# A change to a kernel

A Trainium2 kernel in Tile. Each change is traced through the code before it is run; then its result is given, and at the end why.

## The inputs

From the reference program:

~~~python
D_MODEL = 1024
BATCH = 1
SEQ = 1024
DEPTH = 2
N_EVEN = (DEPTH + 1) // 2
N_ODD = DEPTH // 2
LRU_WIDTH = D_MODEL // 2
LRU_HEADS = 8
LRU_HEAD_DIM = LRU_WIDTH // LRU_HEADS
LRU_CONV = 4
LRU_C = 8.0
LRU_MIN_RAD = 0.9
LRU_MAX_RAD = 0.999
SC_WIDTH = D_MODEL // 2
SC_CONV = 3
EVEN_IN = 2 * LRU_WIDTH + 3 * SC_WIDTH
SGU_WIDTH = D_MODEL // 2
SGU_HEADS = 8
SGU_HEAD_DIM = SGU_WIDTH // SGU_HEADS
CHUNK = 128
FOX_HEADS = 8
FOX_HEAD_DIM = 64
FOX_WIDTH = FOX_HEADS * FOX_HEAD_DIM
Q_BLOCK = 128
ODD_IN = 2 * SGU_WIDTH + 3 * FOX_WIDTH + FOX_HEADS
D_FF = 2816
FFN_CONV = 3
EPS = 1e-6
kernel_name = "hybrid_rglru_shortconv_sgu_fox_block"
_drawn_inputs = setup_inputs
def setup_inputs(seed: int = 0) -> dict:
    key = jax.random.key(seed)
    ks = jax.random.split(key, 32)
    f32 = jnp.float32
    def dense(k, shape, fan_in):
        return jax.random.normal(k, shape, f32) * fan_in ** -0.5
    def gain(k, shape):
        return 1.0 + 0.05 * jax.random.normal(k, shape, f32)
    def bias(k, shape):
        return 0.1 * jax.random.normal(k, shape, f32)
    a_c = jax.random.uniform(ks[9], (N_EVEN, LRU_WIDTH), f32, LRU_MIN_RAD, LRU_MAX_RAD)
    s_base = a_c ** (1.0 / LRU_C)
    lru_lambda = jnp.log(s_base) - jnp.log1p(-s_base)
    return {
        "x": jax.random.normal(ks[0], (BATCH, SEQ, D_MODEL), f32),
        "mix0_norm": gain(ks[1], (N_EVEN, D_MODEL)),
        "mix0_w_in": dense(ks[2], (N_EVEN, D_MODEL, EVEN_IN), D_MODEL),
        "lru_conv_w": dense(ks[3], (N_EVEN, LRU_CONV, LRU_WIDTH), LRU_CONV),
        "lru_conv_b": bias(ks[4], (N_EVEN, LRU_WIDTH)),
        "lru_wa": dense(ks[5], (N_EVEN, LRU_HEADS, LRU_HEAD_DIM, LRU_HEAD_DIM), LRU_HEAD_DIM),
        "lru_ba": bias(ks[6], (N_EVEN, LRU_WIDTH)),
        "lru_wx": dense(ks[7], (N_EVEN, LRU_HEADS, LRU_HEAD_DIM, LRU_HEAD_DIM), LRU_HEAD_DIM),
        "lru_bx": bias(ks[8], (N_EVEN, LRU_WIDTH)),
        "lru_lambda": lru_lambda,
        "sconv_w": dense(ks[10], (N_EVEN, SC_CONV, SC_WIDTH), SC_CONV),
        "sconv_b": bias(ks[11], (N_EVEN, SC_WIDTH)),
        "mix0_w_out": dense(ks[12], (N_EVEN, LRU_WIDTH + SC_WIDTH, D_MODEL), LRU_WIDTH + SC_WIDTH),
        "mix1_norm": gain(ks[13], (N_ODD, D_MODEL)),
        "mix1_w_in": dense(ks[14], (N_ODD, D_MODEL, ODD_IN), D_MODEL),
        "sgu_norm": gain(ks[15], (N_ODD, SGU_WIDTH)),
        "sgu_w": dense(ks[16], (N_ODD, SGU_HEADS, CHUNK, CHUNK), CHUNK),
        "sgu_b": 1.0 + bias(ks[17], (N_ODD, SGU_HEADS, CHUNK)),
        "fox_bf": bias(ks[18], (N_ODD, FOX_HEADS)),
        "mix1_w_out": dense(ks[19], (N_ODD, SGU_WIDTH + FOX_WIDTH, D_MODEL), SGU_WIDTH + FOX_WIDTH),
        "ffn_norm": gain(ks[20], (DEPTH, D_MODEL)),
        "ffn_up": dense(ks[21], (DEPTH, D_MODEL, 2 * D_FF), D_MODEL),
        "ffn_conv_w": dense(ks[22], (DEPTH, FFN_CONV, 2 * D_FF), FFN_CONV),
        "ffn_conv_b": bias(ks[23], (DEPTH, 2 * D_FF)),
        "ffn_down": dense(ks[24], (DEPTH, D_FF, D_MODEL), D_FF),
        "final_norm": gain(ks[25], (D_MODEL,)),
    }
def setup_inputs(seed=0):
    import zlib
    import numpy as np
    out = dict(_drawn_inputs(seed))
    spreads = {}
    factors = {'lru_ba': 6.802, 'lru_bx': 4.326, 'sgu_norm': 5.299, 'fox_bf': 4.769}
    for name, (base, spread) in spreads.items():
        noise = np.random.default_rng([zlib.crc32(name.encode()), seed]).standard_normal(out[name].shape)
        drawn = base * np.exp(spread * noise) if base else spread * noise
        out[name] = __import__('jax').numpy.asarray(drawn.astype(out[name].dtype))
    for name, factor in factors.items():
        out[name] = (out[name] * factor).astype(out[name].dtype)
    return out
~~~

## The kernel

This version passes the check below. Parts that the changes do not touch are left out, as marked.

~~~python
from contextlib import ExitStack
import concourse.bass as bass
import concourse.tile as tile
from concourse import mybir
from concourse.masks import make_identity
from concourse._compat import with_exitstack
F32 = mybir.dt.float32
F32R = mybir.dt.float32r
AF = mybir.ActivationFunctionType
ALU = mybir.AluOpType
AX = mybir.AxisListType
PSUM = bass.MemoryType.PSUM
DRAM = bass.MemoryType.DRAM
P = 128
T = 1024
H = 512
D = 1024
DC = 8
NH = 8
HD = 64
DFF = 2816
NF = DFF // P
EPS = 1e-6
LRU_C = 8.0
GROUPS = [3] * 6 + [4]
HALF = (slice(0, H), slice(H, T))
START = [(a[0], int(a[1])) for a in "r0 r1 s0 r2 s1 p0 r3 s2 p1 s3 p2 w0 p3".split()]
A_STEPS = ((), (0,), (1,), (2,), (3,), (4,), (5,), (6, 7))
def run(*gens):
    for g in gens:
        for _ in g:
            pass
def weave(main, n_main, fill, n_fill):
    done = 0
    for i, _ in enumerate(main):
        while done * n_main < (i + 1) * n_fill:
            if next(fill, 0) is None:
                done += 1
            else:
                done = n_fill
    run(fill)
class Weights:
    def __init__(self, nc, pool, plan):
        self.nc, self.pool, self.plan = nc, pool, plan
        self.raw, self.ready = [], []
        self.n_dma = self.n_conv = self.n_get = 0
    def _dma(self):
        while self.n_dma < min(self.n_conv + 3, len(self.plan)):
            key, ap = self.plan[self.n_dma]
            k, m = ap.shape[1], ap.shape[2]
            w = self.pool.tile([P, DC, P], F32, tag="wst", bufs=3, name=f"wst{self.n_dma}")
            self.nc.sync.dma_start(w[:, :k, :m], ap)
            self.raw.append((w, k, m))
            self.n_dma += 1
    def ahead(self, depth=3, eng=None):
        self._dma()
        while self.n_conv < min(self.n_get + depth, len(self.plan)):
            w, k, m = self.raw[self.n_conv]
            wh = self.pool.tile([P, DC, P], F32R, tag="wh", bufs=3, name=f"wh{self.n_conv}")
            wl = self.pool.tile([P, DC, P], F32R, tag="wl", bufs=3, name=f"wl{self.n_conv}")
            self.nc.scalar.copy(wh[:, :k, :m], w[:, :k, :m])
            (eng or self.nc.vector).tensor_tensor(
                wl[:, :k, :m], w[:, :k, :m], wh[:, :k, :m].bitcast(F32), op=ALU.subtract)
            self.ready.append((wh, wl))
            self.n_conv += 1
            self._dma()
    def get(self, key):
        assert self.plan[self.n_get][0] == key, (self.plan[self.n_get][0], key)
        self.ahead()
        r = self.ready[self.n_get]
        self.n_get += 1
        return r
@with_exitstack
def trunk(ctx: ExitStack, tc: tile.TileContext, x, mix0_norm, mix0_w_in, lru_conv_w, lru_conv_b,
# ... lines 75 to 81 left out
    def win(w, c0):
        return w[0, :, c0:c0 + P].rearrange("(k p) m -> p k m", p=P)
# ... lines 84 to 92 left out
        def up(f):
            for nm, off in (("g", 0), ("v", DFF)):
                c0 = off + f * P
                plan.append((f"{ly}{nm}{f}",
                             ffn_up[ly, :, c0:c0 + P].rearrange("(k p) m -> p k m", p=P)))
        def dn(h, f0, n):
            for oc in range(DC):
                plan.append((f"{ly}d{h}{f0}{oc}",
                             ffn_down[ly, f0 * P:(f0 + n) * P, oc * P:(oc + 1) * P]
                             .rearrange("(k p) m -> p k m", p=P)))
# ... lines 103 to 121 left out
        def p_sgu(c):
            plan.append((f"1g{c}", win(mix1_w_in, 512 + c * P)))
            plan.append((f"1u{c}", win(mix1_w_in, c * P)))
        def p_qkv(c):
            for i, nm in enumerate("qkv"):
                plan.append((f"1{nm}{c}", win(mix1_w_in, 1024 + 512 * i + c * P)))
# ... lines 128 to 137 left out
    cp = ctx.enter_context(tc.tile_pool(name="const", bufs=1))
    wpool = ctx.enter_context(tc.tile_pool(name="wp", bufs=1))
    tmp = ctx.enter_context(tc.tile_pool(name="tmp", bufs=1))
    big = ctx.enter_context(tc.tile_pool(name="big", bufs=2, space=PSUM))
    dram = ctx.enter_context(tc.tile_pool(name="dr", bufs=1, space=DRAM))
    W = Weights(nc, wpool, plan)
    def t4(name):
        return tmp.tile([P, T], F32, tag="t4", bufs=4, name=name)
    def t2(name):
        return tmp.tile([P, H], F32, tag="t2", bufs=4, name=name)
    def pbig(name):
        return big.tile([P, T], F32, tag="big", name=name)
    sml = {}
    def open_sml(name):
        sml["cm"] = tc.tile_pool(name=f"sml{name}", bufs=4, space=PSUM)
        sml["p"] = sml["cm"].__enter__()
    def close_sml():
        sml["cm"].__exit__(None, None, None)
    open_sml("a")
    def psml(name):
        return sml["p"].tile([P, H], F32, tag="sml", name=name)
    eps = cp.tile([P, 1], F32, name="eps")
    dve.memset(eps, EPS)
    junk = cp.tile([P, 1], F32, name="junk")
    act.activation(junk, eps, AF.Abs_reciprocal_sqrt)
    ident = cp.tile([P, P], F32, name="ident")
    make_identity(nc, ident)
    ones = cp.tile([P, P], F32, name="ones")
    pool.memset(ones, 1.0 / D)
    def load_rows(name, groups):
        n = sum(r for _, r in groups)
        raw = tmp.tile([P, P], F32, tag="praw", bufs=2, name=f"raw_{name}")
        at, offs = 0, []
        for ap, r in groups:
            nc.sync.dma_start(raw[at:at + r, :], ap)
            offs.append(at)
            at += r
        t = cp.tile([P, n], F32, name=f"par_{name}")
        return t, offs, raw, n
    def turn_rows(t, offs, raw, n):
        ps = psml("pt")
        pe.transpose(ps[:, :n], raw[:n, :], ident[:n, :n])
        dve.tensor_copy(t, ps[:, :n])
        return t
    def r1(ap):
        return ap.rearrange("a (c p) -> (a c) p", p=P)
    AH = cp.tile([P, DC, T], F32R, name="AH")
    AL = cp.tile([P, DC, T], F32R, name="AL")
    st = {"hT": None, "pool": None}
    def open_h(name):
        st["pool"] = tc.tile_pool(name=f"h_{name}", bufs=1, side="right")
        p = st["pool"].__enter__()
        st["hT"] = p.tile([P, DC, T], F32, name=f"hT_{name}")
    def close_h():
        st["pool"].__exit__(None, None, None)
        st["hT"] = None
    hdr = dram.tile([P, DC, T], F32, name="hdr")
    class Norm:
        def __init__(self, half, gcol, name):
            self.h, self.gcol, self.name = half, gcol, f"{name}{half}"
            self.hT = st["hT"]
            self.ss = None
        def sq(self, c):
            s = HALF[self.h]
            t = self.ss = (t2(f"ss_{self.name}") if c == 0 else self.ss)
            if c == 0:
                act.activation(t, self.hT[:, c, s], AF.Square)
            else:
                q = t2(f"sq_{self.name}{c}")
                act.activation(q, self.hT[:, c, s], AF.Square)
                dve.tensor_tensor(t, t, q, op=ALU.add)
        def rstd(self):
            ps = psml(f"ms_{self.name}")
            pe.matmul(ps, ones, self.ss, start=True, stop=True)
            r0, q = t2(f"r0_{self.name}"), t2(f"q_{self.name}")
            act.activation(r0, ps, AF.Abs_reciprocal_sqrt, bias=eps)
            dve.scalar_tensor_tensor(q, ps, EPS, r0, op0=ALU.add, op1=ALU.mult)
            dve.scalar_tensor_tensor(q, q, -0.5, r0, op0=ALU.mult, op1=ALU.mult)
            dve.scalar_tensor_tensor(r0, q, 1.5, r0, op0=ALU.add, op1=ALU.mult)
            self.r = r0
        def chunk(self, c):
            s = HALF[self.h]
            y = t2(f"y_{self.name}{c}")
            dve.scalar_tensor_tensor(y, self.hT[:, c, s], self.gcol(c), self.r,
                                     op0=ALU.mult, op1=ALU.mult)
            split(AH[:, c, s], AL[:, c, s], y, pool if c % 2 else dve)
        def rest(self):
            self.rstd()
            for c in range(DC):
                self.chunk(c)
    def rsqrt_set():
        act.activation(junk, eps, AF.Abs_reciprocal_sqrt)
    def split(h, l, src, eng=None):
        act.copy(h, src)
        (eng or dve).tensor_tensor(l, src, h.bitcast(F32), op=ALU.subtract)
    def proj_half(ps, w, s, hook=None):
        wh, wl = w
        for k in range(DC):
            for i, (a, b) in enumerate(((wh, AH), (wh, AL), (wl, AH))):
                pe.matmul(ps, a[:, k], b[:, k, s], start=(k == 0 and i == 0),
                          stop=(k == DC - 1 and i == 2))
            if k == 3 and hook is not None:
                hook()
    def proj(key):
        w = W.get(key)
        ps = pbig(key)
        for s in HALF:
            proj_half(ps[:, s], w, s)
        return ps
    def proj_two(k1, k2, hook=None, between=None):
        w1, w2 = W.get(k1), W.get(k2)
        p1, p2 = pbig(k1), pbig(k2)
        for h, s in enumerate(HALF):
            for p_, w in ((p1, w1), (p2, w2)):
                proj_half(p_[:, s], w, s, hook)
                hook = None
            if h == 0 and between is not None:
                between()
        return p1, p2
    def conv(dst, src, taps, bias):
        n = len(taps)
        act.activation(dst, src, AF.Identity, scale=taps[n - 1], bias=bias)
        for j in range(n - 2, -1, -1):
            dl = n - 1 - j
            dve.scalar_tensor_tensor(dst[:, dl:], src[:, :T - dl], taps[j], dst[:, dl:],
                                     op0=ALU.mult, op1=ALU.add)
    def cols(t, off, n=1):
        return lambda c: t[:, off + c:off + c + 1]
    order = [s for s in ("mix0", "ffn0", "mix1", "ffn1") if s in stages] + ["fin"]
    sp_cm = tc.tile_pool(name="start", bufs=1)
    spl = sp_cm.__enter__()
    g0 = spl.tile([P, D], F32, name="g0")
    xs_, last = [], {}
    class Start:
        def __init__(self, half):
            self.h = half
            self.ss = spl.tile([P, 4, 4], F32, name=f"sss{half}")
        def load(self, tt):
            xt = spl.tile([P, D], F32, tag="x", bufs=5, name=f"x{tt}")
            nc.sync.dma_start(xt, x[tt * P:(tt + 1) * P, :])
            xs_.append(xt)
        def root(self, tt):
            y = t4(f"xn{tt}")
            sm = self.ss[:, tt % 4]
            v, r, q = sm[:, 1:2], sm[:, 2:3], sm[:, 3:4]
            act.activation(y, xs_[tt], AF.Square, accum_out=sm[:, 0:1])
            dve.tensor_scalar(v, sm[:, 0:1], 1.0 / D, EPS, op0=ALU.mult, op1=ALU.add)
            act.activation(r, v, AF.Abs_reciprocal_sqrt)
            dve.tensor_tensor(q, v, r, op=ALU.mult)
            dve.scalar_tensor_tensor(q, q, -0.5, r, op0=ALU.mult, op1=ALU.mult)
            dve.scalar_tensor_tensor(r, q, 1.5, r, op0=ALU.add, op1=ALU.mult)
            return y, r
        def scale(self, tt, y, r):
            dve.scalar_tensor_tensor(y, xs_[tt], r, g0, op0=ALU.mult, op1=ALU.mult)
        def put(self, tt, y):
            for q_ in range(2):
                ps = psml(f"xp{tt}{q_}")
                for i in range(4):
                    c = 4 * q_ + i
                    pe.transpose(ps[:, i * P:(i + 1) * P], y[:, c * P:(c + 1) * P], ident)
                src = ps.rearrange("p (i t) -> p i t", i=4)
                dst = slice(4 * q_, 4 * q_ + 4), slice(tt * P, (tt + 1) * P)
                last["act"] = act.copy(AH[:, dst[0], dst[1]], src)
                last["dve"] = dve.tensor_tensor(
                    AL[:, dst[0], dst[1]], src, AH[:, dst[0], dst[1]].bitcast(F32),
                    op=ALU.subtract)
        def rest(self):
            t0 = 4 * self.h
            if self.h == 0:
                warm = psml("warm")
                for _ in range(12):
                    pe.matmul(warm[:, :P], ident, ident, start=True, stop=True)
            ys = {}
            for op, i in START:
                if op == "r":
                    ys[i] = self.root(t0 + i)
                elif op == "s":
                    self.scale(t0 + i, *ys[i])
                elif op == "p":
                    self.put(t0 + i, ys[i][0])
                elif self.h == 0:
                    W.ahead(1, pool)
            if self.h == 1:
                turn_rows(*par_rows)
                sp_cm.__exit__(None, None, None)
# ... lines 323 to 342 left out
        after = order[order.index(f"mix{ly}") + 1]
        open_h(f"o{ly}")
        hT = st["hT"]
        def residual(oc):
            if ly:
                return
            xc = t4(f"xc{oc}").rearrange("p (n c) -> p n c", n=DC)
            nc.sync.dma_start(xc, x[:, oc * P:(oc + 1) * P].rearrange("(n p) c -> p n c", p=P))
            for h in range(2):
                ps = psml(f"xr{oc}{h}")
                for i in range(4):
                    pe.transpose(ps[:, i * P:(i + 1) * P], xc[:, 4 * h + i], ident)
                act.copy(hT[:, oc, HALF[h]], ps)
# ... lines 356 to 385 left out
    def load_cw(ly):
        w = [ffn_conv_w[ly, k].rearrange("(c p) -> c p", p=P) for k in range(3)]
        b = ffn_conv_b[ly].rearrange("(c p) -> c p", p=P)
        rows = (load_rows(f"c{ly}0", [(w[0], 44), (w[1], 44)]),
                load_rows(f"c{ly}1", [(w[2], 44), (b, 44)]))
        def turn():
            cw[ly] = [turn_rows(*r) for r in rows]
        return turn
    def ffn(ly, norms):
        hT = st["hT"]
        after = order[order.index(f"ffn{ly}") + 1]
# ... lines 397 to 399 left out
        fp = tc.tile_pool(name=f"ffn{ly}", bufs=1)
        pl = fp.__enter__()
        def up_tail(f, pg, pv):
            g = t4(f"cg{ly}{f}")
            conv(g, pg, [t(f) for t in taps], bias(f))
            act.activation(g, g, AF.Silu)
            v = t4(f"cv{ly}{f}")
            conv(v, pv, [t(NF + f) for t in taps], bias(NF + f))
            dve.tensor_tensor(v, v, g, op=ALU.mult)
            ah = pl.tile([P, T], F32R, tag="ah", bufs=nbuf, name=f"ah{ly}{f}")
            al = pl.tile([P, T], F32R, tag="al", bufs=nbuf, name=f"al{ly}{f}")
            split(ah, al, v)
            return ah, al
        def up(f):
            if f == 0:
                pg, pv = proj_two(f"{ly}g{f}", f"{ly}v{f}", norms[1].rest)
            else:
                pg = proj(f"{ly}g{f}")
                pv = proj(f"{ly}v{f}")
            return up_tail(f, pg, pv)
        def down(h, tag, f0, a, oc):
            wh, wl = W.get(f"{ly}d{tag}{f0}{oc}")
            s = HALF[h]
            ps = psml(f"dp{ly}{f0}{h}{oc}")
            n = len(a)
            for k in range(n):
                ah, al = a[k]
                for i, (p_, q_) in enumerate(((wh, ah), (wh, al), (wl, ah))):
                    pe.matmul(ps, p_[:, k], q_[:, s], start=(k == 0 and i == 0),
                              stop=(k == n - 1 and i == 2))
            dve.tensor_tensor(hT[:, oc, s], ps, hT[:, oc, s], op=ALU.add)
        def down_both(f0, a, oc):
            wh, wl = W.get(f"{ly}dx{f0}{oc}")
            n = len(a)
            for h in range(2):
                s = HALF[h]
                ps = psml(f"dp{ly}{f0}{h}{oc}")
                for k in range(n):
                    ah, al = a[k]
                    for i, (p_, q_) in enumerate(((wh, ah), (wh, al), (wl, ah))):
                        pe.matmul(ps, p_[:, k], q_[:, s], start=(k == 0 and i == 0),
                                  stop=(k == n - 1 and i == 2))
                dve.tensor_tensor(hT[:, oc, s], ps, hT[:, oc, s], op=ALU.add)
        def finish(f0, a):
# ... lines 444 to 450 left out
            gf = pl.tile([P, D], F32, name="gf")
            nc.sync.dma_start(gf, final_norm.rearrange("(a d) -> a d", a=1).partition_broadcast(P))
            rsqrt_set()
            def residual(tt):
                r = t4(f"res{tt}")
                for q in range(2):
                    ps = psml(f"rt{tt}{q}")
                    for i in range(4):
                        pe.transpose(ps[:, i * P:(i + 1) * P],
                                     hT[:, 4 * q + i, tt * P:(tt + 1) * P], ident)
                    act.copy(r[:, HALF[q]], ps)
                return r
            def part(ps, tt, k0, k1):
                ts_ = slice(tt * P, (tt + 1) * P)
                for s in HALF:
                    for k in range(k0, k1):
                        (ah, al), (wh, wl) = a[k], ws[k]
                        for i, (p_, q_) in enumerate(((ah, wh), (al, wh), (ah, wl))):
                            pe.matmul(ps[:, s], p_[:, ts_], q_[:, s], start=(k == 0 and i == 0),
                                      stop=(k == n - 1 and i == 2), skip_group_check=True)
            def out_tile(tt, ps, r):
                o_ = t4(f"o{tt}")
                sm = pl.tile([P, 4], F32, tag="fsm", bufs=3, name=f"fsm{tt}")
# ... lines 474 to 526 left out
    def mix0(norms):
        pxa, pga = proj_two("0xa0", "0ga0", between=norms[1].rest)
        yp = tc.tile_pool(name="y0", bufs=1)
        ypl = yp.__enter__()
        Y = ypl.tile([P, DC, T], F32, name="Y0")
        lp = tc.tile_pool(name="l0", bufs=1)
        pl = lp.__enter__()
        small = pl.tile([P, 40], F32, name="lsm")
        lam = par[:, o_lam:o_lam + 4]
        al_, th, e, s_, s2, acc, sp4 = (small[:, 4 * i:4 * i + 4] for i in range(7))
# ... lines 537 to 542 left out
        for _ in range(4):
# ... lines 544 to 552 left out
        dve.tensor_tensor(acc, acc, s_, op=ALU.mult)
        dve.tensor_scalar(sp4, lam, -1.0, 0.0, op0=ALU.mult, op1=ALU.max)
        dve.scalar_tensor_tensor(sp4, acc, 2.0, sp4, op0=ALU.mult, op1=ALU.add)
        dve.tensor_scalar(sp4, sp4, LRU_C / 2, None, op0=ALU.mult)
        gw = []
        for nm, wsrc in (("a", lru_wa), ("x", lru_wx)):
# ... lines 559 to 564 left out
            h_ = pl.tile([P, 4, P], F32R, name=f"gwh{nm}")
            l_ = pl.tile([P, 4, P], F32R, name=f"gwl{nm}")
# ... lines 567 to 569 left out
        def lt(name, bufs=1, dt=F32):
            return pl.tile([P, T], dt, tag=name[:-1], bufs=bufs, name=name)
        def gate(name, w, c, xh, xl):
            out_ = []
            for hh, s in enumerate(HALF):
                ps = psml(f"{name}{hh}")
                for i, (a, b) in enumerate(((w[0], xh), (w[0], xl), (w[1], xh))):
                    pe.matmul(ps, a[:, c], b[:, s], start=i == 0, stop=i == 2)
                out_.append((ps, s))
            return out_
# ... lines 580 to 583 left out
        def y_put(c, h):
            split(AH[:, c, HALF[h]], AL[:, c, HALF[h]], Y[:, c, HALF[h]])
        for c in range(4):
# ... lines 587 to 622 left out
            if c == 3:
                for c_ in range(DC - 1):
                    y_put(c_, 0)
                for s in HALF:
                    dve.tensor_tensor(Y[:, 7, s], pbp[:, s], sc[:, s], op=ALU.mult)
                    if s is HALF[0]:
                        y_put(7, 0)
            else:
                dve.tensor_tensor(Y[:, 4 + c, :], pbp, sc, op=ALU.mult)
        lp.__exit__(None, None, None)
        r = out_proj(0, lambda: [y_put(c, 1) for c in range(DC)])
        yp.__exit__(None, None, None)
        return r
    def mix1(norms):
        norms[1].rest()
        close_h()
        close_sml()
        psf_pool = tc.tile_pool(name="psf", bufs=2, space=PSUM)
        ppt_pool = tc.tile_pool(name="ppt", bufs=1, space=PSUM)
        psf, ppt = psf_pool.__enter__(), ppt_pool.__enter__()
        lp = tc.tile_pool(name="l1", bufs=1)
        pl = lp.__enter__()
        def pfill(name):
            return psf.tile([P, H], F32, tag="pf", name=name)
        def half(key, w, s):
            ps = pfill(key)
            wh, wl = w
            for k in range(DC):
                for i, (a, b) in enumerate(((wh, AH), (wh, AL), (wl, AH))):
                    pe.matmul(ps, a[:, k], b[:, k, s], start=(k == 0 and i == 0),
                              stop=(k == DC - 1 and i == 2))
                if k in (3, 7):
                    yield ps
        fraw = pl.tile([P, DC, NH], F32, name="fraw")
        pool.dma_start(fraw, mix1_w_in[0, :, 2560:2568].rearrange("(k p) m -> p k m", p=P))
        fst = pl.tile([P, DC, 16], F32R, name="fst")
        split(fst[:, :, 0:8], fst[:, :, 8:16], fraw)
        bf = pl.tile([8, 1], F32, name="bf")
        pool.dma_start(bf, fox_bf.rearrange("a h -> h a"))
        sel = pl.tile([16, 8], F32, name="sel")
        dve.tensor_tensor(sel, ident[0:16, 0:8], ident[0:16, 8:16], op=ALU.add)
        cdr = dram.tile([NH, T], F32, name="cdr")
        ydr = dram.tile([P, DC, T], F32, name="ydr")
        lx, on8, cr = t4("lx"), t4("on8"), t4("cr")
        pool.memset(on8[:8], 1.0)
        for hh, s in enumerate(HALF):
            pf = pfill(f"f{hh}")
            for k in range(DC):
                for i, b in enumerate((AH, AL)):
                    pe.matmul(pf[0:16], fst[:, k], b[:, k, s], start=(k == 0 and i == 0),
                              stop=(k == DC - 1 and i == 1))
            rows = t2(f"frow{hh}")
            act.copy(rows[0:16], pf[0:16])
            pg = ppt.tile([P, H], F32, tag="acc", name=f"fl{hh}")
            pe.matmul(pg[0:8], sel, rows[0:16], start=True, stop=True)
            dve.tensor_scalar(lx[0:8, s], pg[0:8], bf, None, op0=ALU.add)
        act.activation(cr[0:8], lx[0:8], AF.Abs)
        act.activation(cr[0:8], cr[0:8], AF.Sigmoid)
        act.activation(cr[0:8], cr[0:8], AF.Ln)
        dve.scalar_tensor_tensor(lx[0:8], lx[0:8], 0.0, cr[0:8], op0=ALU.min, op1=ALU.add)
        dve.tensor_tensor_scan(cr[0:8], on8[0:8], lx[0:8], 0.0, op0=ALU.mult, op1=ALU.add)
        nc.sync.dma_start(cdr, cr[0:8])
        stk = {}
        def qkv(pr, first=False):
            e, o_ = 2 * pr, 2 * pr + 1
            for h_ in (e, o_):
                stk[h_] = [pl.tile([P, T], F32R, tag=t, bufs=3, name=f"{t}{h_}")
                           for t in ("qs", "kh")]
                stk[h_].append(pl.tile([P, DC, P], F32R, tag="vv", bufs=3, name=f"vv{h_}"))
                stk[h_].append(pl.tile([P, T], F32, tag="cb", bufs=2, name=f"cb{h_}"))
                nc.sync.dma_start(stk[h_][3], cdr[h_:h_ + 1, :].partition_broadcast(P))
            kl = pl.tile([P, T], F32R, tag="kl", bufs=2, name=f"kl{pr}")
            stk[e].append(kl[0:64])
            stk[o_].append(kl[64:128])
            lo, hi = slice(0, 64), slice(64, 128)
            def tail_q(ps, s):
                for h_, r, nr in ((e, lo, hi), (o_, hi, lo)):
                    q = stk[h_][0]
                    act.activation(q[r, s], ps[r], AF.Copy, scale=-(HD ** -0.5))
                    dve.scalar_tensor_tensor(q[nr, s], ps[r], -(HD ** -0.5), q[r, s].bitcast(F32),
                                             op0=ALU.mult, op1=ALU.subtract)
            def tail_k(ps, s):
                for h_, r, nr in ((e, lo, hi), (o_, hi, lo)):
                    k_ = stk[h_][1]
                    act.copy(k_[r, s], ps[r])
                    dve.tensor_tensor(kl[r, s], ps[r], k_[r, s].bitcast(F32), op=ALU.subtract)
                    pool.tensor_copy(k_[nr, s], k_[r, s].bitcast(F32))
            def tail_v(ps, s, hh):
                v = t2(f"v{pr}{hh}")
                act.copy(v, ps)
                pt = pfill(f"vt{pr}{hh}")
                for i in range(4):
                    pe.transpose(pt[:, i * P:(i + 1) * P], v[:, i * P:(i + 1) * P], ident)
                pv = pt.rearrange("p (n c) -> p n c", n=4)
                for h_, r in ((e, lo), (o_, hi)):
                    vv = stk[h_][2][:, 4 * hh:4 * hh + 4]
                    act.copy(vv[:, :, lo], pv[:, :, r])
                    dve.tensor_tensor(vv[:, :, hi], pv[:, :, r], vv[:, :, lo].bitcast(F32),
                                      op=ALU.subtract)
            def one(nm, w, hh):
                s = HALF[hh]
                for ps in half(f"1{nm}{pr}{hh}", w, s):
                    yield
                {"q": tail_q, "k": tail_k}[nm](ps, s) if nm != "v" else tail_v(ps, s, hh)
                yield
            if first:
                ws = [W.get(f"1{nm}{pr}") for nm in "qkv"]
                for hh in range(2):
                    for nm, w in zip("qkv", ws):
                        yield from one(nm, w, hh)
            else:
                for nm in "qkv":
                    w = W.get(f"1{nm}{pr}")
                    for hh in range(2):
                        yield from one(nm, w, hh)
        def attn(h_):
            qs, kh, vv, cb, kl = stk[h_]
            r0 = 64 * (h_ % 2)
            qr = qs[r0:r0 + 64]
            pts = {}
            def soft(j):
                n = (j + 1) * P
                q_ = slice(j * P, n)
                S = pbig(f"S{h_}{j}")
                for a in range(0, n, H):
                    b = min(a + H, n)
                    pe.matmul(S[:, a:b], qs[:, q_], kh[:, a:b], start=True, stop=False)
                    pe.matmul(S[:, a:b], qr[:, q_], kl[:, a:b], start=False, stop=True)
                cm = pl.tile([P, P], F32, tag="cm", bufs=2, name=f"cm{h_}{j}")
                pool.affine_select(cm, cb[:, q_], [[-1, P]], ALU.is_ge, 1e30, base=0,
                                   channel_multiplier=1)
                sm = pl.tile([P, 4], F32, tag="sm", bufs=4, name=f"sm{h_}{j}")
                Pt = t4(f"P{h_}{j}")
                if j:
                    dve.tensor_tensor_reduce(Pt[:, :j * P], cb[:, :j * P], S[:, :j * P], 1.0, 3e38,
                                             ALU.add, ALU.min, sm[:, 0:1])
                dve.tensor_tensor_reduce(Pt[:, q_], cm, S[:, q_], 1.0, sm[:, 0:1] if j else 3e38,
                                         ALU.add, ALU.min, sm[:, 1:2])
                act.activation(Pt[:, :n], Pt[:, :n], AF.Exp, bias=sm[:, 1:2], scale=-1.0,
                               accum_out=sm[:, 2:3])
                dve.reciprocal(sm[:, 3:4], sm[:, 2:3])
                dve.tensor_scalar(Pt[:, :n], Pt[:, :n], sm[:, 3:4], None, op0=ALU.mult)
                pts[j] = Pt
            def pv(g):
                j0, j1 = pts[2 * g], pts[2 * g + 1]
                acc = ppt.tile([P, H], F32, tag="acc", name=f"acc{h_}{g}")
                todo = None
                def mm(m, th, tl):
                    for i in range(2):
                        kb = 2 * m + i
                        c0 = P if kb == 2 * g + 1 else 0
                        w_ = 256 - c0
                        for z, t in enumerate((th, tl)):
                            pe.matmul(acc[:, c0:256], vv[:, kb], t[:, 256 * i:256 * i + w_],
                                      start=(kb == 0 and z == 0),
                                      stop=(kb == 2 * g + 1 and z == 1), skip_group_check=True)
                for m in range(g + 1):
                    pt = ppt.tile([P, H], F32, tag="pt", name=f"pt{h_}{g}{m}")
                    a = 0
                    for i in range(2):
                        kb = 2 * m + i
                        for src in ((j1,) if kb == 2 * g + 1 else (j0, j1)):
                            pe.transpose(pt[:, a:a + P], src[:, kb * P:(kb + 1) * P], ident)
                            a += P
                    th = pl.tile([P, H], F32R, tag="th", bufs=2, name=f"th{h_}{g}{m}")
                    tl = pl.tile([P, H], F32R, tag="tl", bufs=2, name=f"tl{h_}{g}{m}")
                    act.copy(th[:, :a], pt[:, :a])
                    dve.tensor_tensor(tl[:, :a], pt[:, :a], th[:, :a].bitcast(F32),
                                      op=ALU.subtract)
                    if todo is not None:
                        mm(*todo)
                    todo = (m, th, tl)
                    yield
                mm(*todo)
                yt = pl.tile([64, 256], F32, tag="yt", bufs=3, name=f"yt{h_}{g}")
                act.copy(yt, acc[64:128, :256])
                dve.tensor_tensor(yt, acc[0:64, :256], yt, op=ALU.add)
                nc.sync.dma_start(ydr[r0:r0 + 64, 4 + h_ // 2, 256 * g:256 * g + 256], yt)
            soft(0)
            yield
            soft(1)
            yield
            for g in range(4):
                if g < 3:
                    soft(2 * g + 2)
                    yield
                    soft(2 * g + 3)
                    yield
                yield from pv(g)
        def sgu(c):
            raw = t2(f"sw{c}")[:, :256].rearrange("p (e s) -> p e s", e=2)
            nc.sync.dma_start(raw, sgu_w[0, 2 * c:2 * c + 2].rearrange("e t s -> t e s"))
            gain = pl.tile([P, P], F32, tag="gain", name=f"gain{c}")
            nc.sync.dma_start(gain, sgu_norm[0:1, c * P:(c + 1) * P].partition_broadcast(P))
            pool.affine_select(raw, raw, [[0, 2], [-1, P]], ALU.is_ge, 0.0, base=0,
                               channel_multiplier=1)
            wth = pl.tile([P, 2, P], F32R, tag="wth", name=f"wth{c}")
            wtl = pl.tile([P, 2, P], F32R, tag="wtl", name=f"wtl{c}")
            pw = pfill(f"pw{c}")
            for e in range(2):
                pe.transpose(pw[:, e * P:(e + 1) * P], raw[:, e], ident)
            pw_ = pw[:, :256].rearrange("p (e s) -> p e s", e=2)
            act.copy(wth, pw_)
            dve.tensor_tensor(wtl, pw_, wth.bitcast(F32), op=ALU.subtract)
            yield
            sg = pl.tile([P, T], F32, tag="sg", name=f"sg{c}")
            gvh = pl.tile([P, T], F32R, tag="gvh", name=f"gvh{c}")
            gvl = pl.tile([P, T], F32R, tag="gvl", name=f"gvl{c}")
            w = W.get(f"1g{c}")
            for hh, s in enumerate(HALF):
                gz = t2(f"gz{c}{hh}")
                for ps in half(f"1g{c}{hh}", w, s):
                    yield
                act.activation(gz, ps, AF.Gelu_apprx_tanh)
                yield
                pt = pfill(f"gt{c}{hh}")
                for i in range(4):
                    pe.transpose(pt[:, i * P:(i + 1) * P], gz[:, i * P:(i + 1) * P], ident)
                sq = t2(f"gs{c}{hh}")
                act.activation(sq, pt, AF.Square)
                sm = pl.tile([P, 4, 8], F32, tag="gsm", bufs=2, name=f"gsm{c}{hh}")
                v, r, q = sm[:, 0], sm[:, 1], sm[:, 2]
                dve.tensor_reduce(v, sq.rearrange("p (n d) -> p n d", d=HD), axis=AX.X, op=ALU.add)
                dve.tensor_scalar(v, v, 1.0 / HD, EPS, op0=ALU.mult, op1=ALU.add)
# ... lines 847 to 851 left out
                dve.tensor_tensor(gv.rearrange("p (n d) -> p n d", d=HD),
                                  pt.rearrange("p (n d) -> p n d", d=HD),
                                  r.unsqueeze(2).broadcast_to([P, 8, HD]), op=ALU.mult)
                g3 = gv.rearrange("p (n d) -> p n d", n=4)
                dve.tensor_tensor(g3, g3, gain.unsqueeze(1).broadcast_to([P, 4, P]), op=ALU.mult)
                split(gvh[:, s], gvl[:, s], gv)
                yield
            g3h, g3l = (t.rearrange("p (n d) -> p n d", n=8) for t in (gvh, gvl))
            sg3 = sg.rearrange("p (n d) -> p n d", n=8)
            for e in range(2):
                d_ = slice(e * HD, (e + 1) * HD)
                pm = pfill(f"pm{c}{e}")
                for i, (a, b) in enumerate(((wth, g3h), (wth, g3l), (wtl, g3h))):
                    pe.matmul(pm, a[:, e], b[:, :, d_], start=i == 0, stop=i == 2)
                act.activation(sg3[:, :, d_], pm.rearrange("p (n d) -> p n d", d=HD), AF.Identity,
                               bias=par[:, o_gb + 2 * c + e:o_gb + 2 * c + e + 1])
                yield
            w = W.get(f"1u{c}")
            for hh, s in enumerate(HALF):
                for ps in half(f"1u{c}{hh}", w, s):
                    yield
                u = t2(f"u{c}{hh}")
                act.activation(u, ps, AF.Gelu_apprx_tanh)
                yield
                pt = pfill(f"mt{c}{hh}")
                for i in range(4):
                    n = 4 * hh + i
                    pe.transpose(pt[:, i * P:(i + 1) * P], sg[:, n * P:(n + 1) * P], ident)
                dve.tensor_tensor(u, pt, u, op=ALU.mult)
                nc.sync.dma_start(ydr[:, c, s], u)
                yield
        NA, NS, NQ = 18, 16, 18
        run(qkv(0, first=True))
        for pr in range(4):
            weave(attn(2 * pr), NA, sgu(pr), NS)
            if pr < 3:
                weave(attn(2 * pr + 1), NA, qkv(pr + 1), NQ)
            else:
                run(attn(2 * pr + 1))
        lp.__exit__(None, None, None)
        ppt_pool.__exit__(None, None, None)
        psf_pool.__exit__(None, None, None)
        open_sml("b")
        def y_half(h):
            for c in range(DC):
                y = t2(f"yr{h}{c}")
                nc.sync.dma_start(y, ydr[:, c, HALF[h]])
                split(AH[:, c, HALF[h]], AL[:, c, HALF[h]], y)
        y_half(0)
        return out_proj(1, lambda: y_half(1))
    for s_ in order[:-1]:
        if s_ == "mix0":
            norm = mix0(norm)
        elif s_ == "mix1":
            norm = mix1(norm)
        else:
            norm = ffn(int(s_[-1]), norm)
    close_h()
    close_sml()
_INS = ['x', 'mix0_norm', 'mix0_w_in', 'lru_conv_w', 'lru_conv_b', 'lru_wa', 'lru_ba', 'lru_wx',
        'lru_bx', 'lru_lambda', 'sconv_w', 'sconv_b', 'mix0_w_out', 'mix1_norm', 'mix1_w_in',
        'sgu_norm', 'sgu_w', 'sgu_b', 'fox_bf', 'mix1_w_out', 'ffn_norm', 'ffn_up', 'ffn_conv_w',
        'ffn_conv_b', 'ffn_down', 'final_norm']
_OUTS = [((1, 1024, 1024), 'float32')]
def kernel(**inputs):
# ... lines 917 to 923 left out
    for name in _INS:
        a = _np.ascontiguousarray(inputs[name])
        arrays[f"in_{name}_dram"] = a
        args.append(nc.dram_tensor(f"in_{name}_dram", a.shape, _mybir.dt.from_np(a.dtype), kind="ExternalInput").ap())
    for i, (shape, dtype) in enumerate(_OUTS):
        dt = _mybir.dt.from_np(_np.dtype(dtype))
        args.append(nc.dram_tensor(f"out_{i}_dram", shape, dt, kind="ExternalOutput").ap())
# ... lines 931 to 936 left out
~~~

## The check

Each version is built for the chip and then run in the instruction-level simulator with its race detector on. The run must end, and the outputs must be finite and agree with the reference within bounds. A version can fail by a data race, a semaphore race, a deadlock, NaN or inf, wrong values, a read of memory that it has not written, or a refusal by the build. The simulator fills memory that was never written with NaN and refuses most reads of bytes that still belong to an earlier tile. Tile gives a tile its slot at its first write; tiles of one tag take their slots in the order in which the code first writes them, while other ready work may be reordered; a deadlock over slots is found when the kernel is built.

## Change 1, to the kernel above

~~~diff
--- before.py
+++ after.py
@@ -30,15 +30,16 @@
     for g in gens:
         for _ in g:
             pass
-def weave(main, n_main, fill, n_fill):
+def weave(main, fill, pace):
     done = 0
-    for i, _ in enumerate(main):
-        while done * n_main < (i + 1) * n_fill:
-            if next(fill, 0) is None:
-                done += 1
-            else:
-                done = n_fill
-    run(fill)
+    for pos in main:
+        want = pace(pos)
+        while done < want and fill is not None:
+            if next(fill, "end") == "end":
+                fill = None
+            done += 1
+    if fill is not None:
+        run(fill)
 class Weights:
     def __init__(self, nc, pool, plan):
         self.nc, self.pool, self.plan = nc, pool, plan
@@ -636,14 +637,11 @@
     def mix1(norms):
         norms[1].rest()
         close_h()
-        close_sml()
-        psf_pool = tc.tile_pool(name="psf", bufs=2, space=PSUM)
-        ppt_pool = tc.tile_pool(name="ppt", bufs=1, space=PSUM)
-        psf, ppt = psf_pool.__enter__(), ppt_pool.__enter__()
         lp = tc.tile_pool(name="l1", bufs=1)
         pl = lp.__enter__()
-        def pfill(name):
-            return psf.tile([P, H], F32, tag="pf", name=name)
+        lp2 = tc.tile_pool(name="l1b", bufs=1)
+        pl2 = lp2.__enter__()
+        pfill = psml
         def half(key, w, s):
             ps = pfill(key)
             wh, wl = w
@@ -651,21 +649,22 @@
                 for i, (a, b) in enumerate(((wh, AH), (wh, AL), (wl, AH))):
                     pe.matmul(ps, a[:, k], b[:, k, s], start=(k == 0 and i == 0),
                               stop=(k == DC - 1 and i == 2))
-                if k in (3, 7):
-                    yield ps
-        fraw = pl.tile([P, DC, NH], F32, name="fraw")
+                yield ps
+        fraw = pl2.tile([P, DC, NH], F32, name="fraw")
         pool.dma_start(fraw, mix1_w_in[0, :, 2560:2568].rearrange("(k p) m -> p k m", p=P))
-        fst = pl.tile([P, DC, 16], F32R, name="fst")
+        fst = pl2.tile([P, DC, 16], F32R, name="fst")
         split(fst[:, :, 0:8], fst[:, :, 8:16], fraw)
-        bf = pl.tile([8, 1], F32, name="bf")
+        bf = pl2.tile([8, 1], F32, name="bf")
         pool.dma_start(bf, fox_bf.rearrange("a h -> h a"))
-        sel = pl.tile([16, 8], F32, name="sel")
+        sel = pl2.tile([16, 8], F32, name="sel")
         dve.tensor_tensor(sel, ident[0:16, 0:8], ident[0:16, 8:16], op=ALU.add)
         cdr = dram.tile([NH, T], F32, name="cdr")
         ydr = dram.tile([P, DC, T], F32, name="ydr")
         lx, on8, cr = t4("lx"), t4("on8"), t4("cr")
         pool.memset(on8[:8], 1.0)
-        for hh, s in enumerate(HALF):
+        f_rows = []
+        def f_half(hh):
+            s = HALF[hh]
             pf = pfill(f"f{hh}")
             for k in range(DC):
                 for i, b in enumerate((AH, AL)):
@@ -673,25 +672,30 @@
                               stop=(k == DC - 1 and i == 1))
             rows = t2(f"frow{hh}")
             act.copy(rows[0:16], pf[0:16])
-            pg = ppt.tile([P, H], F32, tag="acc", name=f"fl{hh}")
+            f_rows.append(rows)
+        def f_logit(hh):
+            s, rows = HALF[hh], f_rows[hh]
+            pg = psml(f"fl{hh}")
             pe.matmul(pg[0:8], sel, rows[0:16], start=True, stop=True)
             dve.tensor_scalar(lx[0:8, s], pg[0:8], bf, None, op0=ALU.add)
-        act.activation(cr[0:8], lx[0:8], AF.Abs)
-        act.activation(cr[0:8], cr[0:8], AF.Sigmoid)
-        act.activation(cr[0:8], cr[0:8], AF.Ln)
-        dve.scalar_tensor_tensor(lx[0:8], lx[0:8], 0.0, cr[0:8], op0=ALU.min, op1=ALU.add)
-        dve.tensor_tensor_scan(cr[0:8], on8[0:8], lx[0:8], 0.0, op0=ALU.mult, op1=ALU.add)
-        nc.sync.dma_start(cdr, cr[0:8])
+        def f_end():
+            act.activation(cr[0:8], lx[0:8], AF.Abs)
+            act.activation(cr[0:8], cr[0:8], AF.Sigmoid)
+            act.activation(cr[0:8], cr[0:8], AF.Ln)
+            dve.scalar_tensor_tensor(lx[0:8], lx[0:8], 0.0, cr[0:8], op0=ALU.min, op1=ALU.add)
+            dve.tensor_tensor_scan(cr[0:8], on8[0:8], lx[0:8], 0.0, op0=ALU.mult, op1=ALU.add)
+            nc.sync.dma_start(cdr, cr[0:8])
         stk = {}
         def qkv(pr, first=False):
             e, o_ = 2 * pr, 2 * pr + 1
+            late = pr % 2
             for h_ in (e, o_):
-                stk[h_] = [pl.tile([P, T], F32R, tag=t, bufs=3, name=f"{t}{h_}")
+                p_, n_ = (pl, 1) if late and h_ == o_ else (pl2, 2)
+                stk[h_] = [p_.tile([P, T], F32R, tag=t, bufs=n_, name=f"{t}{h_}")
                            for t in ("qs", "kh")]
-                stk[h_].append(pl.tile([P, DC, P], F32R, tag="vv", bufs=3, name=f"vv{h_}"))
-                stk[h_].append(pl.tile([P, T], F32, tag="cb", bufs=2, name=f"cb{h_}"))
-                nc.sync.dma_start(stk[h_][3], cdr[h_:h_ + 1, :].partition_broadcast(P))
-            kl = pl.tile([P, T], F32R, tag="kl", bufs=2, name=f"kl{pr}")
+                stk[h_].append(p_.tile([P, DC, P], F32R, tag="vv", bufs=n_, name=f"vv{h_}"))
+                stk[h_].append(p_.tile([P, T], F32, tag="cb", bufs=1, name=f"cb{h_}"))
+            kl = (pl if late else pl2).tile([P, T], F32R, tag="kl", bufs=1, name=f"kl{pr}")
             stk[e].append(kl[0:64])
             stk[o_].append(kl[64:128])
             lo, hi = slice(0, 64), slice(64, 128)
@@ -730,11 +734,20 @@
                 for hh in range(2):
                     for nm, w in zip("qkv", ws):
                         yield from one(nm, w, hh)
+                        if hh and nm == "q":
+                            f_half(0)
+                            f_half(1)
+                        elif hh and nm == "k":
+                            f_logit(0)
+                            f_logit(1)
+                            f_end()
             else:
                 for nm in "qkv":
                     w = W.get(f"1{nm}{pr}")
                     for hh in range(2):
                         yield from one(nm, w, hh)
+            for h_ in (e, o_):
+                nc.sync.dma_start(stk[h_][3], cdr[h_:h_ + 1, :].partition_broadcast(P))
         def attn(h_):
             qs, kh, vv, cb, kl = stk[h_]
             r0 = 64 * (h_ % 2)
@@ -765,7 +778,7 @@
                 pts[j] = Pt
             def pv(g):
                 j0, j1 = pts[2 * g], pts[2 * g + 1]
-                acc = ppt.tile([P, H], F32, tag="acc", name=f"acc{h_}{g}")
+                acc = psml(f"acc{h_}{g}")
                 todo = None
                 def mm(m, th, tl):
                     for i in range(2):
@@ -777,7 +790,7 @@
                                       start=(kb == 0 and z == 0),
                                       stop=(kb == 2 * g + 1 and z == 1), skip_group_check=True)
                 for m in range(g + 1):
-                    pt = ppt.tile([P, H], F32, tag="pt", name=f"pt{h_}{g}{m}")
+                    pt = psml(f"pt{h_}{g}{m}")
                     a = 0
                     for i in range(2):
                         kb = 2 * m + i
@@ -798,26 +811,37 @@
                 act.copy(yt, acc[64:128, :256])
                 dve.tensor_tensor(yt, acc[0:64, :256], yt, op=ALU.add)
                 nc.sync.dma_start(ydr[r0:r0 + 64, 4 + h_ // 2, 256 * g:256 * g + 256], yt)
-            soft(0)
-            yield
-            soft(1)
-            yield
-            for g in range(4):
-                if g < 3:
+            return soft, pv
+        def chain(heads):
+            fs = None
+            for h_ in heads:
+                soft, pv = attn(h_)
+                soft(0)
+                yield h_ + 0.02
+                soft(1)
+                yield h_ + 0.04
+                if fs is not None:
+                    yield from at(fs[1](3), h_ + 0.05, 0.05)
+                for g in range(3):
                     soft(2 * g + 2)
-                    yield
+                    yield h_ + 0.2 + 0.25 * g
                     soft(2 * g + 3)
-                    yield
-                yield from pv(g)
+                    yield h_ + 0.25 + 0.25 * g
+                    yield from at(pv(g), h_ + 0.25 + 0.25 * g, 0.1)
+                fs = soft, pv
+            yield from at(fs[1](3), heads[-1] + 0.9, 0.1)
+        def at(gen, pos, span):
+            for i, _ in enumerate(gen):
+                yield pos + span * (i + 1) / 5
         def sgu(c):
             raw = t2(f"sw{c}")[:, :256].rearrange("p (e s) -> p e s", e=2)
             nc.sync.dma_start(raw, sgu_w[0, 2 * c:2 * c + 2].rearrange("e t s -> t e s"))
-            gain = pl.tile([P, P], F32, tag="gain", name=f"gain{c}")
+            gain = pl2.tile([P, P], F32, tag="gain", name=f"gain{c}")
             nc.sync.dma_start(gain, sgu_norm[0:1, c * P:(c + 1) * P].partition_broadcast(P))
             pool.affine_select(raw, raw, [[0, 2], [-1, P]], ALU.is_ge, 0.0, base=0,
                                channel_multiplier=1)
-            wth = pl.tile([P, 2, P], F32R, tag="wth", name=f"wth{c}")
-            wtl = pl.tile([P, 2, P], F32R, tag="wtl", name=f"wtl{c}")
+            wth = pl2.tile([P, 2, P], F32R, tag="wth", name=f"wth{c}")
+            wtl = pl2.tile([P, 2, P], F32R, tag="wtl", name=f"wtl{c}")
             pw = pfill(f"pw{c}")
             for e in range(2):
                 pe.transpose(pw[:, e * P:(e + 1) * P], raw[:, e], ident)
@@ -825,9 +849,9 @@
             act.copy(wth, pw_)
             dve.tensor_tensor(wtl, pw_, wth.bitcast(F32), op=ALU.subtract)
             yield
-            sg = pl.tile([P, T], F32, tag="sg", name=f"sg{c}")
-            gvh = pl.tile([P, T], F32R, tag="gvh", name=f"gvh{c}")
-            gvl = pl.tile([P, T], F32R, tag="gvl", name=f"gvl{c}")
+            sg = pl2.tile([P, T], F32, tag="sg", name=f"sg{c}")
+            gvh = pl2.tile([P, T], F32R, tag="gvh", name=f"gvh{c}")
+            gvl = pl2.tile([P, T], F32R, tag="gvl", name=f"gvl{c}")
             w = W.get(f"1g{c}")
             for hh, s in enumerate(HALF):
                 gz = t2(f"gz{c}{hh}")
@@ -840,7 +864,7 @@
                     pe.transpose(pt[:, i * P:(i + 1) * P], gz[:, i * P:(i + 1) * P], ident)
                 sq = t2(f"gs{c}{hh}")
                 act.activation(sq, pt, AF.Square)
-                sm = pl.tile([P, 4, 8], F32, tag="gsm", bufs=2, name=f"gsm{c}{hh}")
+                sm = pl2.tile([P, 4, 8], F32, tag="gsm", bufs=2, name=f"gsm{c}{hh}")
                 v, r, q = sm[:, 0], sm[:, 1], sm[:, 2]
                 dve.tensor_reduce(v, sq.rearrange("p (n d) -> p n d", d=HD), axis=AX.X, op=ALU.add)
                 dve.tensor_scalar(v, v, 1.0 / HD, EPS, op0=ALU.mult, op1=ALU.add)
@@ -880,18 +904,24 @@
                 dve.tensor_tensor(u, pt, u, op=ALU.mult)
                 nc.sync.dma_start(ydr[:, c, s], u)
                 yield
-        NA, NS, NQ = 18, 16, 18
+        def fill():
+            for pr in range(4):
+                yield from sgu(pr)
+                if pr < 3:
+                    yield from qkv(pr + 1)
         run(qkv(0, first=True))
-        for pr in range(4):
-            weave(attn(2 * pr), NA, sgu(pr), NS)
-            if pr < 3:
-                weave(attn(2 * pr + 1), NA, qkv(pr + 1), NQ)
-            else:
-                run(attn(2 * pr + 1))
+        NS, NQ = 39, 54
+        marks = [0, NS]
+        for pr in range(3):
+            marks += [(pr + 1) * (NS + NQ) + 12, (pr + 1) * (NS + NQ) + NS]
+        marks[-1] = 3 * (NS + NQ) + 12 + (NS - 12) // 2
+        marks.append(3 * (NS + NQ) + NS)
+        def pace(pos):
+            i = int(pos)
+            return marks[i] + (pos - i) * (marks[i + 1] - marks[i])
+        weave(chain(range(8)), fill(), pace)
+        lp2.__exit__(None, None, None)
         lp.__exit__(None, None, None)
-        ppt_pool.__exit__(None, None, None)
-        psf_pool.__exit__(None, None, None)
-        open_sml("b")
         def y_half(h):
             for c in range(DC):
                 y = t2(f"yr{h}{c}")
~~~

### Trace

1. The hunks in order.
- `weave(main, fill, pace)`: the filler no longer drains per head pair. It is paced by positions and drained once, at the very end.
- `mix1` head: `psf`, `ppt` and the `close_sml`/`open_sml("b")` pair go. All small PSUM tiles use tag `sml` (4 buffers), and a second SBUF pool `pl2` appears.
- `half` yields after every `k` (8 yields, was 2).
- Forget gate: `fraw`, `fst`, `bf`, `sel` move to `pl2`; the loop becomes `f_half`, `f_logit`, `f_end`.
- `qkv`: tiles go to `pl` or `pl2` by parity, with `cb` bufs=1 and `kl` bufs=1. The gate calls sit between projections, and the `cb` DMA moves to the end of the generator.
- `attn` returns `soft, pv`; `chain` and `at` drive them. `acc` and `pt` use `psml`.
- `sgu` tiles move to `pl2`.
- `fill`, `marks` and `pace` replace the per-pair weaves; the pools close in the order `lp2`, `lp`.

2. PSUM banks. `big` is 2 x [128,1024] fp32, which is 4 banks; `sml` is 4 x [128,512], which is 4 banks. The total is 8, the limit in the Trainium skill's PSUM page. Can tag `sml` lock up? `acc` holds one slot through `pv(g)`, a filler `ps` holds one, and `pt` tiles pass through the other two. Each `pt` is read by `act.copy(th...)` and the subtraction before the next is needed. Two slots always turn over.

3. SBUF. Old `qs`, `kh`, `vv`: 3 x 3 x 4 KiB = 36, `cb` 8, `kl` 8, giving 52 KiB. New `pl2`: 3 x 2 x 4 = 24, plus `cb` 4 and `kl` 4, giving 32. New `pl`: 12 + 4 + 4 = 20. The sum is 52 again, so there is no growth.

4. Gate order in `qkv(0, first=True)`. The order is q0 k0 v0 q1, `f_half(0)`, `f_half(1)`, k1, `f_logit` twice, `f_end`, v1, then the `cb` DMAs. `f_logit` reads `f_rows[hh]`, appended by `f_half`. `lx` is fully written by the two `f_logit` calls before `act.activation(cr[0:8], lx[0:8], AF.Abs)`. `cdr` is written by `f_end` before its reads for `cb0` and `cb1`. `run(qkv(0, first=True))` exhausts the generator, so both DMAs after its last yield are issued. Between `frow0` and `f_logit` no other `t2` is created. Sound.

5. `cb` with one buffer: `cb0` and `cb1` both lie in `pl2`. The DMA of `cb1` needs the slot of `cb0`, whose last reader is `soft(7)` of head 0. Does head 0 need anything behind that DMA? It needs `qs0`, `kh0`, `kl`, `vv0` and `cb0`, all written earlier, and other ready work may pass the waiting DMA. In `chain`, head 1's `soft(0)` follows head 0's `soft(7)`, and the deferred `pv(3)` reads no `cb`. No cycle arises here.

6. Ring order of the others. `qs`/`kh`/`vv` in `pl2` serve heads 0, 1, 2, 4, 5, 6. Head 2 takes head 0's slot, head 4 takes head 1's, head 5 takes head 2's. `kl` in `pl2` serves pairs 0 and 2, in `pl` pairs 1 and 3. Each earlier user stands earlier in the chain than the head that needs the new tile.

7. Now the pacing, since no drain ends a pair. Question: is `qkv(1)` completely written when `chain` traces head 2's first read? Yields of `one`: 8 from `half` plus 1 after the tail, 9; six of them give 54, matching `NQ`. Yields of `sgu`: 1 after the weights; per `hh` for `g`, 8 + 1 + 1 = 10, twice 20; 2 in the `e` loop; per `hh` for `u`, 10, twice 20. The printed lines give 43, against `NS` = 39. Five lines of `sgu` are left out, and any yield there would only raise this count. The old count by the same reading is 19 against the old `NS` = 16; that was harmless because the old `weave` ended with `run(fill)` per pair. The new one does not.

8. `marks` by hand. It starts `[0, 39]`, then gains 105, 132, 198, 225, 291, 318; the last becomes 279 + 12 + 13 = 304, and 318 is appended: `[0, 39, 105, 132, 198, 225, 291, 304, 318]`. The largest position is 7.9 + 0.1 x 4/5 = 7.98, so `marks[8]` exists and no index error occurs.

9. Positions of head 1: 1.02, 1.04, then `pv(3)` of head 0 at 1.06 to 1.09, then 1.20, 1.25, 1.27, 1.45, 1.50, 1.52, 1.54, 1.70, 1.75, and `pv(2)` at 1.77, 1.79, 1.81. The next action of `chain` is `attn(2)` and `soft(0)`, traced before `yield h_ + 0.02`. So the filler's last advance used `pace(1.81)` = 39 + 0.81 x 66 = 92.46, and `done` is 93.

10. Where is the filler after 93 `next` calls? `sgu(0)` used 43, so `qkv(1)` has reached its 50th yield. Yields 1 to 18 are q, 19 to 36 are k, 37 to 45 are v half 0. Calls 46 to 50 are five `k` steps of v half 1. Thus `qs2`, `kh2` and `kl1` are written. `tail_v` for half 1 has not run, and neither has `nc.sync.dma_start(stk[h_][3], cdr[h_:h_ + 1, :].partition_broadcast(P))`. That loop follows the last yield, so it executes in call 43 + 54 + 1 = 98. Even with `sgu` at exactly 39 yields it would execute in call 94, still after 93.

11. Head 2's `soft(0)` then traces `pool.affine_select(cm, cb[:, q_], ...)` with `cb = stk[2][3]`. The key exists because `qkv(1)` created the tile at its start, so there is no Python error. Nothing written so far stores to `cb2`. Tile orders a read after writes that precede it in the trace, and here none does. The DMA comes at the next advance, `pace(2.02)` = 105.54, which traces it behind `soft(0)`. It can only be ordered after the read. The `cb2` tile has not even been given its slot, since that happens at the first write.

12. Middle and late trips. Head 4: `pace(3.81)` = 132 + 53.46 = 185.46, so 186 calls. `qkv(2)` occupies calls 141 to 194, with DMAs in 195; `cb4` is unwritten too. Head 6: `pace(5.81)` = 278.46, so 279, while `qkv(3)` ends at 291; `cb6` likewise. There 279 - 237 = 42 yields are done, so q and k are complete but v half 0 is not. Head 6's `soft(1)` follows an advance to 292, so its later reads are covered.

13. Tail of the change: `lp2` closes before `lp`, in stack order. The remaining `close_sml()` closes pool "a", still open for `out_proj`, whose body is left out. Nothing further is found there.

14. Weighing. The fault is in the trace order, so it holds on every schedule: head 2's first score block reads its decay row tile before any instruction has written it. The builder's own reaction to an unwritten tile is not shown. It could refuse the read at build or fail to place it, but the thing met is a read of bytes never written for that tile, still belonging to an earlier `cb` or unfilled. Forecast: failure by that read.

Verdict before the run: it reads memory that it has not written, or goes out of bounds (chance of passing: 7 in 100).

### Result

The version read memory that it had not written, or went out of bounds.

~~~text
RuntimeError: Attempt to read data for sbuf tensor cb2_7794 (id: 793) accessed memory that's potentially conflicting with
  - cb1_7073 (line 697, id: 705)
~~~

## Trying a fix

Steps 9 to 11 found it: `cb2` (id 793) is the tile head 2 reads before its DMA, and `cb1` (id 705) is the earlier tile in that single slot, created by line 697's `tag="cb"` allocation. Step 12 covers heads 4 and 6.

~~~diff
--- before.py
+++ after.py
@@ -816,4 +816,5 @@
             fs = None
             for h_ in heads:
+                yield h_
                 soft, pv = attn(h_)
                 soft(0)
@@ -911,5 +912,5 @@
                     yield from qkv(pr + 1)
         run(qkv(0, first=True))
-        NS, NQ = 39, 54
+        NS, NQ = 43, 54
         marks = [0, NS]
         for pr in range(3):
~~~

With `NS` 43 the advances before heads 2, 4 and 6 reach 109, 206 and 303 calls; the `cb` DMAs need 98, 195 and 292. The old marks would leave head 6 at 291, one short. The margin of 11 absorbs a few hidden yields in `sgu`. No tile is added, and `cb2` follows head 1's last `cb` read. A slot deadlock from the changed trace order, or a race hidden behind the first fault, remains possible. Chance of passing: 85 in 100.

The patched version passed the check.

The run confirms that the cause was right and that both edits together pass; neither was tested alone, and nothing ran on a chip. The patch cures the fault: the `cb` DMAs now precede their reads in the trace. It keeps the paced filler: the advance to each head's mark now stands before that head's `soft(0)`. The 43 and the margin of 11 likely hold, given the lines left out of `sgu`, and the order still rests on `marks`: a drain of `qkv(pr)` alone, not of the whole `fill()`, before head `2 * pr` would make it certain.

## Why change 1 failed

The check's own rule decides: most reads of bytes that still belong to an earlier tile are refused, this one among them. Before the change each `weave` ended with `run(fill)`, and the `cb` DMA stood at the start of `qkv`, so it was traced before the head that reads the tile.

A chip would be harmed, by the code: nothing orders this read after the DMA, so head 2's first block would use bytes other than its own decay row.

The trace in hindsight. Steps 9 to 11 decided it. Recounted, `marks`, 92.46, 105.54, 185.46 and 278.46 all hold.

Step 4 has a false sentence: "Between `frow0` and `f_logit` no other `t2` is created". `f_half(1)` creates one, `frow1`; with four `t2` buffers it does no harm.

Step 7's 43 rests on `sgu`, partly left out, but step 10 shows that 39 would also be late.

The result settles step 14's doubt about the reaction to an unwritten tile. The late loads in step 12 were not reported in the failing run; by count the patched version traces them before heads 4 and 6 read.

To carry over. When a change drops the drain between a paced filler generator and its consumer, count the filler calls made before each first read, including code after the filler's last yield, and compare with the call that traces the write.
